# A change to a kernel

A Trainium2 kernel in raw Bass. Each change is traced through the code before it is run; then its result is given, and at the end why.

## The inputs

From the reference program:

~~~python
D_MODEL = 1024
BATCH = 1
SEQ = 1024
DEPTH = 2
HEAD_DIM = 64
N_MIXERS = 4
HEADS_PER_MIXER = D_MODEL // (N_MIXERS * HEAD_DIM)
GROUP_WIDTH = HEADS_PER_MIXER * HEAD_DIM
MIX_WIDTH = N_MIXERS * GROUP_WIDTH
BLOCK = 128
NORM_EPS = 1e-6
MLA_Q_RANK = 192
MLA_KV_RANK = 128
MLA_NOPE = 32
MLA_ROPE = 32
MLA_V = HEAD_DIM
ROPE_BASE = 10000.0
DILATED_PAIRS = ((128, 1), (512, 4), (2048, 16))
DIL_ALIGN = BLOCK * 16
SWA_WINDOW = 128
SWA_KV_HEADS = 2
SWA_GROUP = HEADS_PER_MIXER // SWA_KV_HEADS
N_GROUPS = 4
EXPERTS_PER_GROUP = 8
N_EXPERTS = N_GROUPS * EXPERTS_PER_GROUP
TOP_K = 2
D_EXPERT = 256
EXPERT_BLOCK = 128
IN_SPLITS = (MLA_Q_RANK, MLA_KV_RANK, MLA_ROPE, 3 * GROUP_WIDTH, 3 * GROUP_WIDTH, HEADS_PER_MIXER, GROUP_WIDTH, 2 * SWA_KV_HEADS * HEAD_DIM)
IN_WIDTH = sum(IN_SPLITS)
kernel_name = 'hybrid_headgroup_mla_dilated_fox_swa_hmoe'
_drawn_inputs = setup_inputs
def setup_inputs(seed: int = 0) -> dict:
    key = jax.random.key(seed)
    ks = jax.random.split(key, 20)
    def nrm(k, shape, scale):
        return jax.random.normal(k, shape, jnp.float32) * scale
    def gain(k, shape):
        return 1.0 + 0.02 * jax.random.normal(k, shape, jnp.float32)
    H = HEADS_PER_MIXER
    return {
        'x': nrm(ks[0], (BATCH, SEQ, D_MODEL), 1.0),
        'norm1_g': gain(ks[1], (DEPTH, D_MODEL)),
        'w_in': nrm(ks[2], (DEPTH, D_MODEL, IN_WIDTH), D_MODEL ** -0.5),
        'mla_gcq': gain(ks[3], (DEPTH, MLA_Q_RANK)),
        'mla_gckv': gain(ks[4], (DEPTH, MLA_KV_RANK)),
        'mla_wuq': nrm(ks[5], (DEPTH, MLA_Q_RANK, H * (MLA_NOPE + MLA_ROPE)), MLA_Q_RANK ** -0.5),
        'mla_wukv': nrm(ks[6], (DEPTH, MLA_KV_RANK, H * (MLA_NOPE + MLA_V)), MLA_KV_RANK ** -0.5),
        'qk_gq': gain(ks[7], (DEPTH, N_MIXERS, HEAD_DIM)),
        'qk_gk': gain(ks[8], (DEPTH, N_MIXERS, HEAD_DIM)),
        'fox_bf': 2.0 + 0.5 * jax.random.normal(ks[9], (DEPTH, H), jnp.float32),
        'sink': nrm(ks[10], (DEPTH, H), 0.5),
        'w_o': nrm(ks[11], (DEPTH, MIX_WIDTH, D_MODEL), 0.5 * MIX_WIDTH ** -0.5),
        'norm2_g': gain(ks[12], (DEPTH, D_MODEL)),
        'w_rg': nrm(ks[13], (DEPTH, D_MODEL, N_GROUPS), D_MODEL ** -0.5),
        'b_rg': nrm(ks[14], (DEPTH, N_GROUPS), 0.01),
        'w_re': nrm(ks[15], (DEPTH, D_MODEL, N_EXPERTS), D_MODEL ** -0.5),
        'b_re': nrm(ks[16], (DEPTH, N_EXPERTS), 0.01),
        'w1': nrm(ks[17], (DEPTH, N_EXPERTS, D_MODEL, D_EXPERT), D_MODEL ** -0.5),
        'w3': nrm(ks[18], (DEPTH, N_EXPERTS, D_MODEL, D_EXPERT), D_MODEL ** -0.5),
        'w2': nrm(ks[19], (DEPTH, N_EXPERTS, D_EXPERT, D_MODEL), D_EXPERT ** -0.5),
    }
def setup_inputs(seed=0):
    import zlib
    import numpy as np
    out = dict(_drawn_inputs(seed))
    spreads = {}
    factors = {'norm1_g': 2.763,
     'mla_gcq': 6.918,
     'mla_gckv': 5.742,
     'qk_gq': 3.596,
     'qk_gk': 4.575,
     'sink': 8.0}
    for name, (base, spread) in spreads.items():
        noise = np.random.default_rng([zlib.crc32(name.encode()), seed]).standard_normal(out[name].shape)
        drawn = base * np.exp(spread * noise) if base else spread * noise
        out[name] = jnp.asarray(drawn.astype(out[name].dtype))
    for name, factor in factors.items():
        out[name] = (out[name] * factor).astype(out[name].dtype)
    return out
~~~

## The kernel

This version passes the check below. Parts that the changes do not touch are left out, as marked.

~~~python
from contextlib import ExitStack
import concourse.bass as bass
from concourse import mybir
ALU = mybir.AluOpType
ACT = mybir.ActivationFunctionType
AX = mybir.AxisListType
F32 = mybir.dt.float32
I32 = mybir.dt.int32
U32 = mybir.dt.uint32
P = 128
EPS = 1e-6
NEG = -1e30
HD = 64
HEADS = 4
MIXERS = 4
NQR, NKV, NROPE, NNOPE = 192, 128, 32, 32
GW = HEADS * HD
CHUNKS = (352, 384, 384, 384, 388, 512)
AUG = HD + 2
# ... lines 20 to 22 left out
        self.sem, self.per_pass = sem, per_pass
    def at(self, done, k):
        return done * self.per_pass + k
def trunk(nc, ins, consts, scratch, out):
    x_in = ins["x"]
    _, SEQ, D = x_in.shape
    L = ins["w_in"].shape[0]
    NT = SEQ // P
    KT = D // P
    E = ins["w1"].shape[1]
    F = ins["w1"].shape[3]
    NG = ins["w_rg"].shape[2]
    PER = E // NG
    R = NG + E
# ... lines 37 to 45 left out
    with ctx:
        def sb(name, shape, dt=F32):
            return ctx.enter_context(nc.sbuf_tensor(name, shape, dt))
# ... lines 49 to 53 left out
        bank_pairs = [ctx.enter_context(nc.psum_tensor(f"banks{b}", [P, 1024], F32)) for b in range(4)]
        banks = [bank_pairs[b // 2][:, 512 * (b % 2):512 * (b % 2) + 512] for b in range(8)]
        ident = sb("ident", [P, P])
        ones = sb("ones", [P, P])
        w_lat = sb("w_lat", [P, 1024])
        upto = sb("upto", [P, P])
        before = sb("before", [P, P])
# ... lines 61 to 76 left out
        rs = sb("rs", [P, NT, 30])
        fg = sb("fg", [P, NT, HEADS])
        fox = sb("fox", [P, 4, NT, HEADS])
# ... lines 80 to 90 left out
        with nc.Block() as block:
            @block.sync
            def _(sp):
# ... lines 94 to 104 left out
            def _(dve):
# ... lines 106 to 118 left out
        s.NT = NT
        s.PER = PER
        s.R = R
        s.SEQ = SEQ
        s.bank_pairs = bank_pairs
        s.banks = banks
        s.base_row = base_row
        s.before = before
# ... lines 127 to 133 left out
        s.fox = fox
# ... lines 135 to 148 left out
        s.ones = ones
# ... lines 150 to 158 left out
        s.rs = rs
# ... lines 160 to 165 left out
        s.upto = upto
# ... lines 167 to 192 left out
def bcast(ap, shape):
    return ap.to_broadcast(shape)
def project_signals(s):
    sig = s.counted
    NT = s.NT
# ... lines 198 to 206 left out
    g.mm = sig("projected", 6 * NT)
# ... lines 208 to 221 left out
def project(nc, s, g, layer):
    P_, NT, KT = P, s.NT, s.KT
    D = s.D
# ... lines 225 to 238 left out
    bk = s.banks
    ins = s.ins
    def blockfn(block):
        @block.sync
        def _(sp):
# ... lines 244 to 254 left out
        def _(pe):
            def transpose_x(i, j):
                pe.wait_ge(g.x[j].sem, g.x[j].at(layer, 16 * (i + 1)))
                xs = x_t[j].rearrange("p (q k) -> p k q", k=KT)
                for k in range(KT):
                    mm = pe.transpose(bk[3 + k // 4][:, (k % 4) * P:(k % 4 + 1) * P], xs[:, k, :], s.ident[:, :])
                mm.then_inc(g.xT.sem, 1)
            def tile(i, j, last):
                t = 2 * i + j
                def chunk(c):
# ... lines 265 to 273 left out
                    for k in range(KT):
                        mm = pe.matmul(bk[b][:, 0:CHUNKS[c]], uT[j][:, k, :], w_ch[c][:, k, :],
                                       start=(k == 0), stop=(k == KT - 1))
                    mm.then_inc(g.mm.sem, 1)
# ... lines 278 to 284 left out
                for n, (a, b) in enumerate(((0, 128), (128, 192), (192, 320))):
                    mm = pe.transpose(bk[5][0:b - a, n * P:(n + 1) * P], lat[j][:, a:b], s.ident[:, :])
                mm.then_inc(g.lT.sem, 1)
# ... lines 288 to 303 left out
        def _(act):
# ... lines 305 to 315 left out
            for h in range(HEADS):
                tabs.append((s.gain_a[:, h, :], gq[0].partition_broadcast(P)))
                tabs.append((s.gain_a[:, HEADS + h, :], gk[0].partition_broadcast(P)))
# ... lines 319 to 336 left out
            def tile(i, j, last):
                t = 2 * i + j
                def evac(c):
                    n = 6 * j + c
                    b = n % 3
                    act.wait_ge(g.mm.sem, g.mm.at(layer, 6 * t + c + 1))
# ... lines 343 to 345 left out
                    elif c < 3:
                        dst = pm[1][:, t, (c - 1) * 384:c * 384]
                    elif c < 5:
# ... lines 349 to 351 left out
                    if c == 4:
                        nc.scalar.activation(s.fg[:, t, :], bk[b][:, 384:388], ACT.Copy,
                                             scale=s.rx[:, j, 2:3]).then_inc(g.mo.sem, 1)
                    nc.scalar.activation(dst, bk[b][:, 0:(384 if c == 4 else CHUNKS[c])], ACT.Copy,
# ... lines 356 to 371 left out
                for n in range(3):
                    q = 64 if n == 1 else P
                    nc.scalar.activation(latT[j][0:q, n, :], bk[5][0:q, n * P:(n + 1) * P], ACT.Copy,
# ... lines 375 to 377 left out
            nc.scalar.activation(s.junk[:, 1:2], s.eps[:, 0:1], ACT.Copy).then_inc(g.mo.sem, 3)
# ... lines 379 to 385 left out
        def _(dve):
            dve.wait_ge(g.small.sem, g.small.at(layer, g.small.per_pass))
            nc.vector.tensor_scalar(s.gain_qk[0:HD, 0:MIXERS], s.gain_raw[0:HD, 0:MIXERS], HD ** -0.5, None,
                                    ALU.mult)
# ... lines 390 to 393 left out
            def evac_x(i, j):
                t = 2 * i + j
                dve.wait_ge(g.x_rt.sem, g.x_rt.at(layer, t + 1))
                nc.vector.reciprocal(s.rx[:, j, 2:3], s.rx[:, j, 1:2]).then_inc(g.x_r.sem, 1)
                dve.wait_ge(g.xT.sem, g.xT.at(layer, t + 1))
                for half in range(2):
                    nc.vector.tensor_tensor(
                        uT[j][:, 4 * half:4 * half + 4, :], bk[3 + half][:, :].rearrange("p (k n) -> p k n", k=4),
                        bcast(s.gain1[:, 4 * half:4 * half + 4].unsqueeze(2), [P, 4, P]),
                        ALU.mult).then_inc(g.uT.sem, 1)
            def tile(i, j, last):
# ... lines 405 to 408 left out
                nc.vector.reciprocal(s.rl[:, j, 2, :], s.rl[:, j, 1, :]).then_inc(g.l_r.sem, 1)
                pa = pm[0][:, t, :]
                kva = bk[7][:, 0:384].rearrange("p (h c) -> p h c", h=HEADS)
                ka = pa[:, GW:2 * GW].rearrange("p (h c) -> p h c", h=HEADS)
                dve.wait_ge(g.am.sem, g.am.at(layer, t + 1))
                dve.wait_ge(g.l_r.sem, g.l_r.at(layer, t + 1))
                nc.vector.tensor_scalar(pa[:, 0:GW], bk[6][:, 0:GW], s.rl[:, j, 2, 0:1], None,
                                        ALU.mult).then_inc(g.ao.sem, 1)
                nc.vector.tensor_scalar(ka[:, :, 0:NNOPE], kva[:, :, 0:NNOPE], s.rl[:, j, 2, 1:2], None,
                                        ALU.mult).then_inc(g.ao.sem, 1)
                nc.vector.tensor_scalar(pa[:, 2 * GW:3 * GW].rearrange("p (h c) -> p h c", h=HEADS),
                                        kva[:, :, NNOPE:NNOPE + HD], s.rl[:, j, 2, 1:2], None,
                                        ALU.mult).then_inc(g.ao.sem, 1)
                nc.vector.tensor_tensor(ka[:, :, NNOPE:HD],
                                        bcast(lat[j][:, 320:352].unsqueeze(1), [P, HEADS, NROPE]),
                                        bcast(s.ones[:, 0:NROPE].unsqueeze(1), [P, HEADS, NROPE]),
                                        ALU.mult).then_inc(g.ao.sem, 1)
# ... lines 426 to 435 left out
        def _(pool):
            wait_alone(pool, s, g.small.sem, g.small.at(layer, g.small.per_pass))
            def tile(i, j):
# ... lines 439 to 441 left out
                qk = pm[0][:, t, 0:2 * GW]
                nc.gpsimd.tensor_tensor(sqb[:, 0:512], qk, qk, ALU.mult).then_inc(g.sq.sem, 1)
                wait_alone(pool, s, g.sq.sem, g.sq.at(layer, 4 * t + 1))
                nc.gpsimd.tensor_tensor(qk, qk, s.gain_a[:, :, :].rearrange("p h c -> p (h c)"),
                                        ALU.mult).then_inc(g.rope.sem, 1)
                hv = qk.rearrange("p (h c) -> p h c", c=HD)
                x1, x2 = hv[:, :, 32:48], hv[:, :, 48:64]
                co = bcast(s.cos_sin[:, 0, t, :].unsqueeze(1), [P, 8, 16])
                si = bcast(s.cos_sin[:, 1, t, :].unsqueeze(1), [P, 8, 16])
                wait_alone(pool, s, g.rope.sem, g.rope.at(layer, 7 * t + 1))
                for a, (u, v) in enumerate(((x1, co), (x2, si), (x2, co), (x1, si))):
                    nc.gpsimd.tensor_tensor(rot[:, a], u, v, ALU.mult).then_inc(g.rope.sem, 1)
                wait_alone(pool, s, g.rope.sem, g.rope.at(layer, 7 * t + 5))
                nc.gpsimd.tensor_tensor(x1, rot[:, 0], rot[:, 1], ALU.subtract).then_inc(g.rope.sem, 1)
                nc.gpsimd.tensor_tensor(x2, rot[:, 2], rot[:, 3], ALU.add).then_inc(g.rope.sem, 1)
                for m, reads in ((1, 3), (2, 6), (3, 7)):
                    w = 512 if m < 3 else 384
                    wait_alone(pool, s, g.mo.sem, g.mo.at(layer, 7 * t + reads + 3))
                    pq = pm[m][:, t, 0:w]
                    nc.gpsimd.tensor_tensor(sqb[:, 512 * m:512 * m + w], pq, pq, ALU.mult).then_inc(g.sq.sem, 1)
            with pool.Fori(0, NT // 2) as i:
                tile(i, 0)
                tile(i, 1)
# ... lines 465 to 488 stand in the diff
    issued, upto = [], 0
    for st in steps:
        ahead = AHEAD_WINDOW if st.window else AHEAD
        end = min(len(steps), st.i + ahead + 1)
        issued.append(list(range(upto, end)))
        upto = max(upto, end)
    return steps, issued
def qk_group(st):
    return st.k - 4 if st.pair + 1 < PAIRS and 4 <= st.k < 12 else None
def mix_half(st):
    return st.k - 2 if st.pair > 0 and st.k in (2, 3) else None
def plan_ring(steps):
    ring = [("qk", (0, q)) for q in range(8)]
    for st in steps:
        if mix_half(st) is not None:
# ... lines 504 to 510 stand in the diff
    sig = s.counted
    NT = s.NT
    steps, _ = plan_steps(NT)
    n = len(steps)
    groups = sum(len(st.blocks) for st in steps)
    g = Shared()
    g.rt = sig("head_roots_taken", 1)
    g.rsr = sig("head_scales_ready", 1)
    g.fxd = sig("fox_vector_steps", 3)
    g.fxa = sig("fox_scalar_steps", 3)
    g.fxp = sig("fox_summed", 1)
    g.fxo = sig("fox_cumulated", 2)
    g.causal = sig("causal_table_loaded", 16)
    g.bias = [sig(f"bias_table_loaded{j}", 16 * 4) for j in range(2)]
    g.wo = sig("w_o_loaded", 16)
    g.stage = sig("heads_scaled", 2 * HEADS * MIXERS + 2 * HEADS)
    g.qkt = sig("qk_transposed", 8 * PAIRS)
    g.qko = sig("qkT_ready", 8 * PAIRS)
    g.lg = sig("logits_done", n)
    g.mx = sig("logits_biased", n)
# ... lines 531 to 537 stand in the diff
    g.on = sig("heads_normalised", HEADS * MIXERS)
    g.ot = sig("mix_transposed", 2 * PAIRS)
    g.oo = sig("mixT_ready", 2 * PAIRS)
    return g
def attend(nc, s, g, layer):
    NT, SEQ = s.NT, s.SEQ
    bk, pm = s.banks, s.pm
    w = s.r_win
    steps, issued = plan_steps(NT)
    ring = plan_ring(steps)
    ring_at = {name: n for n, name in enumerate(ring)}
    kinds = [kind for kind, _ in ring]
    def cut(at, n, count):
        return [w[:, at + j * n:at + (j + 1) * n] for j in range(count)]
    qs = [a.rearrange("p (t c) -> p t c", c=AUG) for a in cut(0, 528, 2)]
    ks = [a.rearrange("p (t c) -> p t c", c=AUG) for a in cut(1056, 528, 2)]
    qT, kT = cut(2112, 1024, 4), cut(6208, 1024, 4)
    weights = w[:, 10304:13376]
    pT = cut(13376, 1024, 2)
    bias = cut(15424, 1024, 2)
    o_s = w[:, 17472:18496].rearrange("p (t c) -> p t c", c=P)
    negmax, den, sinkexp, rden = (
        w[:, 18496 + 32 * n:18528 + 32 * n].rearrange("p (a b) -> p a b", a=HEADS) for n in range(4))
# ... lines 561 to 563 left out
    neg_cum, pos_cum = s.cum[:, 1], s.cum[:, 0]
    def stages_done(pair, j):
        n = 2 * pair + j + 1
        return 2 * n + 2 * min(max(n - 2 * HEADS, 0), HEADS)
    def table(st):
        if st.window:
            return bias[st.j][:, 2 * P - st.nk:2 * P]
# ... lines 571 to 576 stand in the diff
            sp.dma_start(causal, s.consts["causal"]).then_inc(g.causal.sem, 16)
            for m in (1, 3):
                if m == 3:
                    sp.wait_ge(g.on.sem, g.on.at(layer, 2 * HEADS))
                    sp.dma_start(s.w_o, s.ins["w_o"][layer].rearrange("(k p) n -> p k n", p=P)).then_inc(g.wo.sem, 16)
                for h in range(HEADS):
                    if h >= 2 or m == 3:
                        pair = 2 * m + h // 2
                        sp.wait_ge(g.mx.sem, g.mx.at(layer, 2 * NT * pair))
                    src, n = (s.consts["dilated"][h], SEQ) if m == 1 else (s.consts["window"][h], 2 * P)
# ... lines 587 to 609 stand in the diff
                wait_alone(pe, s, g.stage.sem, g.stage.at(layer, stages_done(pair, j)))
                bank = bank_for(("qk", (pair, q)))
                for t in range(4):
                    mm = pe.transpose(bank[0:K, t * P:(t + 1) * P], (qs, ks)[a][j][:, 4 * half + t, 0:K],
                                      s.ident[:, :])
                mm.then_inc(g.qkt.sem, 1)
            def transpose_mix(pair, half):
                pe.wait_ge(g.on.sem, g.on.at(layer, 2 * pair + 2))
                bank = bank_for(("mix", (pair, half)))
                for t in range(4):
                    mm = pe.transpose(bank[:, t * P:(t + 1) * P], o_s[:, 4 * half + t, :], s.ident[:, :])
                mm.then_inc(g.ot.sem, 1)
            def logits(st):
                K = AUG if st.m == 2 else HD
                pe.wait_ge(g.qko.sem, g.qko.at(layer, 8 * st.pair + 4 * st.j + 4))
                used = {st.bank + c // 512 for c, _ in st.blocks}
                before = [x.i for x in steps[:st.i] if used & {x.bank + c // 512 for c, _ in x.blocks}]
                if before:
                    pe.wait_ge(g.mx.sem, g.mx.at(layer, before[-1] + 1))
                q = 2 * (st.pair % 2) + st.j
                for c, cw in st.blocks:
                    mm = pe.matmul(bk[st.bank + c // 512][:, 0:cw], qT[q][0:K, st.qb * P:(st.qb + 1) * P],
                                   kT[q][0:K, st.k0 + c:st.k0 + c + cw], start=True, stop=True)
                mm.then_inc(g.lg.sem, 1)
# ... lines 634 to 657 stand in the diff
                if mix_half(st) is not None:
                    transpose_mix(st.pair - 1, mix_half(st))
                if qk_group(st) is not None:
                    transpose_heads(st.pair + 1, qk_group(st))
                transpose_weights(st)
                if st.i > 0:
                    values(steps[st.i - 1])
            values(steps[-1])
            for half in range(2):
                transpose_mix(PAIRS - 1, half)
        @block.scalar
        def _(act):
            nc.scalar.activation(s.rs[:, :, :], s.ssq[:, :, :], ACT.Sqrt, scale=1.0 / HD,
                                 bias=s.eps[:, 0:1]).then_inc(g.rt.sem, 1)
            act.wait_ge(g.fxd.sem, g.fxd.at(layer, 1))
            nc.scalar.activation(s.fox[:, 1], s.fox[:, 0], ACT.Abs).then_inc(g.fxa.sem, 1)
            act.wait_ge(g.fxa.sem, g.fxa.at(layer, 1))
            nc.scalar.activation(s.fox[:, 1], s.fox[:, 1], ACT.Exp, scale=-1.0).then_inc(g.fxa.sem, 1)
            act.wait_ge(g.fxa.sem, g.fxa.at(layer, 2))
            nc.scalar.activation(s.fox[:, 2], s.fox[:, 1], ACT.Ln, bias=s.ones[:, 0:1]).then_inc(g.fxa.sem, 1)
            def exponentials(st):
                act.wait_ge(g.ng.sem, g.ng.at(layer, st.i + 1))
# ... lines 680 to 693 stand in the diff
                if st.window and st.k >= 2 * NT - 2:
                    nc.scalar.activation(sinkexp[:, st.slot, :], negmax[:, st.slot, :], ACT.Exp,
                                         bias=s.sink_b[:, st.head:st.head + 1]).then_inc(g.sk.sem, 1)
        @block.vector
        def _(dve):
# ... lines 699 to 717 stand in the diff
                for dst, col, r in ((qs[j], HD * h, 8 * m + h), (ks[j], GW + HD * kv, 8 * m + HEADS + kv)):
                    nc.vector.tensor_tensor(dst[:, :, 0:HD], pm[m][:, :, col:col + HD],
                                            bcast(s.rs[:, :, r:r + 1], [P, NT, HD]),
                                            ALU.mult).then_inc(g.stage.sem, 1)
                if m == 2:
                    nc.vector.tensor_copy(ks[j][:, :, HD:HD + 1], neg_cum[:, :, h:h + 1]).then_inc(g.stage.sem, 1)
                    nc.vector.tensor_copy(qs[j][:, :, HD + 1:AUG], pos_cum[:, :, h:h + 1]).then_inc(
                        g.stage.sem, 1)
            def evac_heads(pair, q):
                j, a, half = q // 4, q // 2 % 2, q % 2
                m = pair // 2
                K = AUG if m == 2 else HD
# ... lines 730 to 736 stand in the diff
                    dve.wait_ge(g.bias[st.j].sem,
                                g.bias[st.j].at(layer, 16 * (st.pair % 2 + 1) + (32 if st.window else 0)))
                wait_alone(dve, s, g.lg.sem, g.lg.at(layer, st.i + 1))
                behind = [x.i for x in steps[:st.i] if x.at < st.at + st.nk and st.at < x.at + x.nk]
# ... lines 741 to 747 stand in the diff
                dve.wait_ge(g.mx.sem, g.mx.at(layer, st.i + 1))
# ... lines 749 to 765 stand in the diff
                                        ALU.mult).then_inc(g.on.sem, 1)
# ... lines 767 to 778 stand in the diff
                for i in issued[st.i]:
                    bias_and_max(steps[i])
                if st.pair + 1 < PAIRS and st.k in (2, 3):
                    scale_head(st.pair + 1, st.k - 2)
                if mix_half(st) is not None:
# ... lines 784 to 789 stand in the diff
                    normalise(st.pair - 1, 1)
# ... lines 791 to 798 stand in the diff
    with eng.Fori(1, n - 1) as i:
        body(i)
    body(n - 1)
def first(i):
    return isinstance(i, int) and i == 0
def out_signals(s):
    sig = s.counted
    NT = s.NT
    half = 16 * NT // 2
    g = Shared()
    g.wr = sig("router_weights_loaded", 32)
    g.x = [sig(f"residual_loaded{j}", half) for j in range(2)]
    g.hs = [sig(f"h_stored{j}", half) for j in range(2)]
    g.xs = [sig(f"normed_stored{j}", half) for j in range(2)]
# ... lines 813 to 816 left out
    g.rt = sig("h_root_taken", NT)
# ... lines 818 to 824 left out
def out_route(nc, s, g, layer):
    NT, KT, D, R, NG = s.NT, s.KT, s.D, s.R, s.NG
    bk, pairs, ins = s.banks, s.bank_pairs, s.ins
# ... lines 828 to 839 left out
    with nc.Block() as block:
        @block.sync
        def _(sp):
# ... lines 843 to 862 left out
        def _(pe):
            def project_tile(i, j):
                t = 2 * i + j
                pe.wait_ge(g.mt.sem, g.mt.at(layer, t + 1))
                for c in range(2):
                    for k in range(KT):
                        mm = pe.matmul(bk[2 * j + c][:, :], mt[j][:, k, :], s.w_o[:, k, 512 * c:512 * c + 512],
                                       start=(k == 0), stop=(k == KT - 1))
                mm.then_inc(g.wo.sem, 1)
            def body(i):
                for j in range(2):
# ... lines 874 to 878 left out
                    for k in range(KT):
                        mm = pe.transpose(bk[4 + k // 4][:, (k % 4) * P:(k % 4 + 1) * P], xs[:, k, :], s.ident[:, :])
                    mm.then_inc(g.xt.sem, 1)
# ... lines 882 to 884 left out
                    for k in range(KT):
                        mm = pe.matmul(bk[6][:, 0:R], xnT[j][:, k, :], w_r[:, k, :], start=(k == 0),
                                       stop=(k == KT - 1))
                    mm.then_inc(g.lm.sem, 1)
# ... lines 889 to 894 left out
        def _(act):
            def body(i):
                for j in range(2):
# ... lines 898 to 904 left out
                    nc.scalar.activation(s.rx[:, j, 1:2], s.rx[:, j, 0:1], ACT.Sqrt,
                                         bias=s.eps[:, 0:1]).then_inc(g.rt.sem, 1)
                    act.wait_ge(g.r.sem, g.r.at(layer, t + 1))
                    nc.scalar.activation(xn_t[j], h_t[j], ACT.Copy, scale=s.rx[:, j, 2:3]).then_inc(g.xn.sem, 1)
            over_pairs(act, NP, body)
        @block.vector
        def _(dve):
            def stage_mix(i, j):
                nc.vector.tensor_scalar(mt[j], mixT[:, :, bass.ds((2 * i + j) * P, P)], 1.0, None,
                                        ALU.mult).then_inc(g.mt.sem, 1)
            def body(i):
                for j in range(2):
# ... lines 917 to 924 left out
                    dve.wait_ge(g.rt.sem, g.rt.at(layer, t + 1))
                    nc.vector.reciprocal(s.rx[:, j, 2:3], s.rx[:, j, 1:2]).then_inc(g.r.sem, 1)
                    dve.wait_ge(g.xt.sem, g.xt.at(layer, t + 1))
                    for half in range(2):
                        nc.vector.tensor_tensor(
                            xnT[j][:, 4 * half:4 * half + 4, :], bk[4 + half].rearrange("p (k n) -> p k n", k=4),
                            bcast(s.gain2[:, 4 * half:4 * half + 4].unsqueeze(2), [P, 4, P]),
                            ALU.mult).then_inc(g.xo.sem, 1)
# ... lines 933 to 939 left out
    sig = s.counted
# ... lines 941 to 946 left out
def route(nc, s, g, layer):
    NT, NG, PER, E = s.NT, s.NG, s.PER, s.E
    bk, lg, t_ = s.banks, s.lg, s.r_tile
    at = [0]
# ... lines 951 to 970 left out
    steps = 16 + 16 + 28
    with nc.Block() as block:
        g.v.per_pass = ROUTE_STEPS
        @block.vector
        def _(dve):
# ... lines 976 to 987 left out
            g.dg_at = link(v.tensor_tensor(dg, gl[:, :, 0:NG], bcast(gm[:, :, 0:1], [P, NT, NG]), ALU.subtract))
            link(v.tensor_copy(gif, gi[:, :, 0:1]))
            link(v.tensor_tensor(oh, bcast(s.iota[:, 0:NG].unsqueeze(1), [P, NT, NG]),
                                 bcast(gif, [P, NT, NG]), ALU.is_equal))
            link(v.tensor_scalar(oh, oh, -1.0, BIG, ALU.add, ALU.mult))
            for t in range(NT):
                link(v.tensor_tensor(masked[:, t, :].rearrange("p (g e) -> p g e", g=NG),
                                     lg[:, t, NG:NG + E].rearrange("p (g e) -> p g e", g=NG),
                                     bcast(oh[:, t, :].unsqueeze(2), [P, NG, PER]), ALU.add))
# ... lines 997 to 1029 left out
        def _(act):
# ... lines 1031 to 1035 left out
        def _(pe):
            pe.wait_ge(g.v.sem, g.v.at(layer, g.m_at))
            pe.matmul(bk[0][:, 0:NT * E], s.before[:, :], mm_.rearrange("p t e -> p (t e)"), start=True, stop=False)
            for t in range(NT - 1):
                mm = pe.matmul(bk[0][:, (t + 1) * E:NT * E], s.ones[:, :],
                               bcast(mm_[:, t:t + 1, :], [P, NT - 1 - t, E]), start=False, stop=(t == NT - 2))
            mm.then_inc(g.p.sem, 1)
            for t in range(NT):
                mm = pe.matmul(bk[1][:, 0:E], s.ones[:, :], mm_[:, t, :], start=(t == 0), stop=(t == NT - 1))
            mm.then_inc(g.p.sem, 1)
        @block.gpsimd
        def _(pool):
# ... lines 1048 to 1055 left out
def wait_alone(eng, s, sem, value):
    reg = s.wait_value[eng.engine]
    eng.reg_mov(reg, value)
    value = eng.snap(reg)
    eng.wait_ge(s.start_sets.sem, 1)
    eng.wait_ge(sem, value)
def expert_signals(s):
    sig = s.counted
    E, NT = s.E, s.NT
# ... lines 1065 to 1068 left out
    g.w2 = [sig(f"w2_loaded{j}", 8 * E) for j in range(2)]
# ... lines 1070 to 1084 left out
    g.st = [sig(f"layer_stored{j}", 8 * NT) for j in range(2)]
    return g
def experts(nc, s, g, layer, rnd):
    NT, KT, E, F, D = s.NT, s.KT, s.E, s.F, s.D
    bk, pairs, ins = s.banks, s.bank_pairs, s.ins
    w = s.r_proj
    at = [0]
# ... lines 1092 to 1095 left out
    w2 = [a.rearrange("p (k n) -> p k n", k=F // P) for a in pair_of(F // P * D)]
# ... lines 1097 to 1101 left out
    at[0] = 0
# ... lines 1103 to 1110 left out
    def count(eng):
        return eng.snap(s.rounds_done[eng.engine])
    def next_round(eng):
        eng.reg_add(s.rounds_done[eng.engine], s.rounds_done[eng.engine], 1)
    with nc.Block() as block:
        @block.sync
        def _(sp):
            done = count(sp)
            sp.dma_start(idx, table_r[rnd]).then_inc(g.ix.sem, 16)
            def body(i):
                for j in range(2):
# ... lines 1122 to 1130 left out
                    sp.dma_start(w2[j], ins["w2"][layer, e].rearrange("(k p) n -> p k n", p=P)).then_inc(
                        g.w2[j].sem, 16)
# ... lines 1133 to 1149 left out
        def _(pool):
# ... lines 1151 to 1171 left out
        def _(pe):
            done = count(pe)
            def transpose_tokens(i, j):
                pe.wait_ge(g.gx[j].sem, g.gx[j].at(done, 16 * (i + 1)))
                xs = xg[j].rearrange("p (q k) -> p k q", k=KT)
                for k in range(KT):
                    mm = pe.transpose(bk[k // 4][:, (k % 4) * P:(k % 4 + 1) * P], xs[:, k, :], s.ident[:, :])
                mm.then_inc(g.xt.sem, 1)
            def body(i):
                for j in range(2):
# ... lines 1182 to 1186 left out
                    for k in range(KT):
                        mm = pe.matmul(bk[2 + j][:, 0:2 * F], xT[j][:, k, :], w13[j][:, k, :], start=(k == 0),
                                       stop=(k == KT - 1))
                    mm.then_inc(g.hm.sem, 1)
# ... lines 1191 to 1193 left out
                    for k in range(F // P):
                        mm = pe.transpose(bk[4][:, k * P:(k + 1) * P], hid[j][:, k * P:(k + 1) * P], s.ident[:, :])
                    mm.then_inc(g.ht.sem, 1)
                    pe.wait_ge(g.ho.sem, g.ho.at(done, e + 1))
                    pe.wait_ge(g.w2[j].sem, g.w2[j].at(done, 16 * (i + 1)))
# ... lines 1199 to 1201 left out
                    for c in range(2):
                        for k in range(F // P):
                            mm = pe.matmul(bk[6 + c][:, :], hidT[j][:, k, :], w2[j][:, k, 512 * c:512 * c + 512],
                                           start=(k == 0), stop=(k == F // P - 1))
                    mm.then_inc(g.ym.sem, 1)
# ... lines 1207 to 1210 left out
        def _(act):
            done = count(act)
            def body(i):
                for j in range(2):
# ... lines 1215 to 1218 left out
                    nc.scalar.activation(hidT[j], bk[4][:, 0:F].rearrange("p (k n) -> p k n", n=P),
                                         ACT.Copy).then_inc(g.ho.sem, 1)
# ... lines 1221 to 1223 left out
                    nc.scalar.activation(y_t[j][:, 0:512], bk[6][:, :], ACT.Copy).then_inc(g.ya.sem, 1)
# ... lines 1225 to 1230 left out
        def _(dve):
            done = count(dve)
            def evac_tokens(i, j):
                e = 2 * i + j
                dve.wait_ge(g.xt.sem, g.xt.at(done, e + 1))
                for half in range(2):
                    nc.vector.tensor_tensor(
                        xT[j][:, 4 * half:4 * half + 4, :], bk[half].rearrange("p (k n) -> p k n", k=4),
                        bcast(s.gain2[:, 4 * half:4 * half + 4].unsqueeze(2), [P, 4, P]),
                        ALU.mult).then_inc(g.xo.sem, 1)
            def body(i):
                for j in range(2):
                    e = 2 * i + j
                    dve.wait_ge(g.sl.sem, g.sl.at(done, e + 1))
                    nc.vector.tensor_tensor(hid[j], sil[j], bk[2 + j][:, F:2 * F], ALU.mult).then_inc(g.hd.sem, 1)
# ... lines 1246 to 1264 left out
            for t in range(NT):
# ... lines 1266 to 1268 left out
                for k in range(2):
                    nc.vector.scalar_tensor_tensor(out=h_t[j], in0=yg[j][k], scalar=geff[:, 2 * t + k:2 * t + k + 1],
                                                   in1=h_t[j], op0=ALU.mult, op1=ALU.add).then_inc(g.ad.sem, 1)
# ... lines 1272 to 1274 left out
def tables(seq, experts_n):
    import numpy as np
    p = np.arange(P)
    nt = seq // P
# ... lines 1279 to 1283 left out
    mult = sum(((dist >= 0) & (dist <= w) & (dist % dl == 0)).astype(np.float64)
# ... lines 1285 to 1287 left out
    window = [np.where((near >= 0) & (near < P), -sl * near, NEG) for sl in slopes[:HEADS]]
# ... lines 1289 to 1323 left out
~~~

## The check

Each version is built for the chip and then run in the instruction-level simulator with its race detector on. The run must end, and the outputs must be finite and agree with the reference within bounds. A version can fail by a data race, a semaphore race, a deadlock, NaN or inf, wrong values, a read of memory that it has not written, or a refusal by the build. The simulator fills memory that was never written with NaN and refuses most reads of bytes that still belong to an earlier tile.

## Change 1, to the kernel above

~~~diff
--- before.py
+++ after.py
@@ -465,24 +465,31 @@
     with nc.Block() as block:
         blockfn(block)
 PAIRS = MIXERS * HEADS // 2
-AHEAD, AHEAD_WINDOW = 2, 4
+AHEAD, AHEAD_WINDOW = 2, 3
+RING = 3
 def key_span(m, qb):
     k0 = max(0, qb - 1) * P if m == 3 else 0
     return k0, (qb + 1) * P - k0
+def head_at(pair, k, nt):
+    return (k + (k >= nt) + pair) % 2
 class Step:
     def __init__(self, i, nt):
         self.i = i
         self.pair, k = i // (2 * nt), i % (2 * nt)
         self.k = k
         self.m = self.pair // 2
-        self.j = k % 2
-        self.qb = k // 2 if self.j == 0 else nt - 1 - k // 2
+        self.j = head_at(self.pair, k, nt)
+        self.qb = k // 2 if (k % 2 == 0) == (k < nt) else nt - 1 - k // 2
         self.head = 2 * (self.pair % 2) + self.j
         self.slot = self.head
         self.k0, self.nk = key_span(self.m, self.qb)
         self.window = self.m == 3
-        self.bank = i % 4 if self.window else 2 * (i % 2)
-        self.at = 256 * (i % 8) if self.window else 1024 * (i % 3)
+        if self.window:
+            self.bank, self.at = i % 3, 256 * (i % 12)
+        elif k % 2:
+            self.bank, self.at = 0, 1024 * (i // 2 % 2)
+        else:
+            self.bank, self.at = 2, 2048 + 512 * (i // 2 % 2)
         self.blocks = [(c, min(512, self.nk - c)) for c in range(0, self.nk, 512)]
 def plan_steps(nt):
     steps = [Step(i, nt) for i in range(2 * nt * PAIRS)]
@@ -504,7 +511,7 @@
             ring.append(("mix", (st.pair - 1, mix_half(st))))
         if qk_group(st) is not None:
             ring.append(("qk", (st.pair + 1, qk_group(st))))
-        ring += [("w", (st.i, c)) for c, _ in st.blocks]
+        ring += [("w2" if c else "w", st.i) for c, _ in st.blocks]
     ring += [("mix", (PAIRS - 1, half)) for half in range(2)]
     return ring
 def attend_signals(s):
@@ -531,7 +538,8 @@
     g.ng = sig("negmax_ready", n)
     g.ex = sig("weights_ready", n)
     g.pt = sig("weights_transposed", groups)
-    g.po = sig("weightsT_ready", groups)
+    g.po = sig("weightsT_ready", n)
+    g.pd = sig("weightsT_second_ready", groups - n)
     g.pv = sig("values_summed", n)
     g.sk = sig("sink_terms_ready", HEADS)
     g.dn = sig("denominators_ready", HEADS * (MIXERS + 1))
@@ -571,6 +579,10 @@
         return (bias[st.j] if st.m == 1 else causal)[:, SEQ - st.nk:SEQ]
     def last_group(st):
         return sum(len(x.blocks) for x in steps[:st.i + 1])
+    def seconds(st):
+        return last_group(st) - st.i - 1
+    def ring_bank(name):
+        return 3 + ring_at[name] % RING
     with nc.Block() as block:
         @block.sync
         def _(sp):
@@ -587,23 +599,13 @@
                     sp.dma_start(bias[h % 2][:, 0:n], src).then_inc(g.bias[h % 2].sem, 16)
         @block.tensor
         def _(pe):
-            pe.wait_ge(g.fxd.sem, g.fxd.at(layer, 3))
-            ls = s.fox[:, 3]
-            pe.matmul(bk[6][:, 0:NT * HEADS], s.upto[:, :], ls.rearrange("p t h -> p (t h)"),
-                      start=True, stop=False)
-            for t in range(NT - 1):
-                left = NT - 1 - t
-                mm = pe.matmul(bk[6][:, (t + 1) * HEADS:NT * HEADS], s.ones[:, :],
-                               bcast(ls[:, t:t + 1, :], [P, left, HEADS]),
-                               start=False, stop=(t == NT - 2))
-            mm.then_inc(g.fxp.sem, 1)
             def bank_for(name):
                 n = ring_at[name]
-                if n >= 2:
-                    kind = kinds[n - 2]
-                    sem = {"qk": g.qko, "w": g.po, "mix": g.oo}[kind]
-                    wait_alone(pe, s, sem.sem, sem.at(layer, kinds[:n - 1].count(kind)))
-                return bk[4 + n % 2]
+                if n >= RING:
+                    kind = kinds[n - RING]
+                    sem = {"qk": g.qko, "w": g.po, "w2": g.pd, "mix": g.oo}[kind]
+                    wait_alone(pe, s, sem.sem, sem.at(layer, kinds[:n - RING + 1].count(kind)))
+                return bk[ring_bank(name)]
             def transpose_heads(pair, q):
                 j, a, half = q // 4, q // 2 % 2, q % 2
                 K = AUG if pair // 2 == 2 else HD
@@ -634,24 +636,36 @@
             def transpose_weights(st):
                 pe.wait_ge(g.ex.sem, g.ex.at(layer, st.i + 1))
                 for c, cw in st.blocks:
-                    bank = bank_for(("w", (st.i, c)))
+                    bank = bank_for(("w2" if c else "w", st.i))
                     for b in range(0, cw, P):
                         at = st.at + c + b
                         mm = pe.transpose(bank[:, b:b + P], weights[:, at:at + P], s.ident[:, :])
                     mm.then_inc(g.pt.sem, 1)
             def values(st):
-                pe.wait_ge(g.po.sem, g.po.at(layer, last_group(st)))
+                pe.wait_ge(g.po.sem, g.po.at(layer, st.i + 1))
                 if st.pair > 0 and st.k < 2:
-                    pe.wait_ge(g.on.sem, g.on.at(layer, 2 * st.pair - 1 + st.j))
+                    pe.wait_ge(g.on.sem, g.on.at(layer, 2 * st.pair - 1 + st.k))
                 v0 = 384 + HD * (st.head // 2) if st.window else 2 * GW + HD * st.head
                 for b in range(0, st.nk, P):
+                    if b == 512:
+                        pe.wait_ge(g.pd.sem, g.pd.at(layer, seconds(st)))
                     mm = pe.matmul(bk[6 + st.j][:, st.qb * HD:(st.qb + 1) * HD], pT[st.i % 2][:, b:b + P],
                                    pm[st.m][:, (st.k0 + b) // P, v0:v0 + HD], start=(b == 0),
                                    stop=(b == st.nk - P))
                 mm.then_inc(g.pv.sem, 1)
-            pe.wait_ge(g.fxo.sem, g.fxo.at(layer, 2))
             for q in range(8):
                 transpose_heads(0, q)
+            pe.wait_ge(g.fxd.sem, g.fxd.at(layer, 3))
+            ls = s.fox[:, 3]
+            pe.matmul(bk[6][:, 0:NT * HEADS], s.upto[:, :], ls.rearrange("p t h -> p (t h)"),
+                      start=True, stop=False)
+            for t in range(NT - 1):
+                left = NT - 1 - t
+                mm = pe.matmul(bk[6][:, (t + 1) * HEADS:NT * HEADS], s.ones[:, :],
+                               bcast(ls[:, t:t + 1, :], [P, left, HEADS]),
+                               start=False, stop=(t == NT - 2))
+            mm.then_inc(g.fxp.sem, 1)
+            pe.wait_ge(g.fxo.sem, g.fxo.at(layer, 2))
             for st in steps:
                 for i in issued[st.i]:
                     logits(steps[i])
@@ -680,14 +694,13 @@
                 x = weights[:, st.at:st.at + st.nk]
                 nc.scalar.activation(x, x, ACT.Exp, bias=negmax[:, st.slot, st.qb:st.qb + 1],
                                      accum_out=den[:, st.slot, st.qb:st.qb + 1]).then_inc(g.ex.sem, 1)
+            for i in issued[0]:
+                exponentials(steps[i])
             for st in steps:
-                for n, (c, cw) in enumerate(st.blocks):
-                    if st.i == 0:
-                        for i in issued[0]:
-                            exponentials(steps[i])
-                    act.wait_ge(g.pt.sem, g.pt.at(layer, last_group(st) - len(st.blocks) + n + 1))
-                    nc.scalar.activation(pT[st.i % 2][:, c:c + cw], bk[4 + ring_at[("w", (st.i, c))] % 2][:, 0:cw],
-                                         ACT.Copy).then_inc(g.po.sem, 1)
+                n = st.blocks[0][1]
+                act.wait_ge(g.pt.sem, g.pt.at(layer, last_group(st) - len(st.blocks) + 1))
+                nc.scalar.activation(pT[st.i % 2][:, 0:n], bk[ring_bank(("w", st.i))][:, 0:n],
+                                     ACT.Copy).then_inc(g.po.sem, 1)
                 if st.i > 0:
                     for i in issued[st.i]:
                         exponentials(steps[i])
@@ -699,19 +712,8 @@
             for j in range(2):
                 nc.vector.memset(qs[j][:, :, HD:HD + 1], 1.0)
                 nc.vector.memset(ks[j][:, :, HD + 1:HD + 2], 1.0)
-            dve.wait_ge(g.rt.sem, g.rt.at(layer, 1))
-            nc.vector.reciprocal(s.rs[:, :, :], s.rs[:, :, :]).then_inc(g.rsr.sem, 1)
             nc.vector.tensor_tensor(s.fox[:, 0], s.fg[:, :, :], bcast(s.fox_b[:, :].unsqueeze(1), [P, NT, HEADS]),
                                     ALU.add).then_inc(g.fxd.sem, 1)
-            dve.wait_ge(g.fxa.sem, g.fxa.at(layer, 3))
-            dve.wait_ge(g.fxd.sem, g.fxd.at(layer, 1))
-            nc.vector.tensor_scalar(s.fox[:, 3], s.fox[:, 0], 0.0, None, ALU.min).then_inc(g.fxd.sem, 1)
-            dve.wait_ge(g.fxd.sem, g.fxd.at(layer, 2))
-            nc.vector.tensor_tensor(s.fox[:, 3], s.fox[:, 3], s.fox[:, 2], ALU.subtract).then_inc(g.fxd.sem, 1)
-            dve.wait_ge(g.fxp.sem, g.fxp.at(layer, 1))
-            flat = bk[6][:, 0:NT * HEADS].rearrange("p (t h) -> p t h", h=HEADS)
-            nc.vector.tensor_copy(pos_cum, flat).then_inc(g.fxo.sem, 1)
-            nc.vector.tensor_scalar(neg_cum, flat, -1.0, None, ALU.mult).then_inc(g.fxo.sem, 1)
             def scale_head(pair, j):
                 m, h = pair // 2, 2 * (pair % 2) + j
                 kv = pair % 2 if m == 3 else h
@@ -730,7 +732,7 @@
                 dve.wait_ge(g.qkt.sem, g.qkt.at(layer, 8 * pair + q + 1))
                 nc.vector.tensor_scalar(
                     (qT, kT)[a][2 * (pair % 2) + j][0:K, 512 * half:512 * half + 512],
-                    bk[4 + ring_at[("qk", (pair, q))] % 2][0:K, :],
+                    bk[ring_bank(("qk", (pair, q)))][0:K, :],
                     s.gain_qk[0:K, MIXERS * a + m:MIXERS * a + m + 1], None, ALU.mult).then_inc(g.qko.sem, 1)
             def bias_and_max(st):
                 if st.k < 2 and st.m in (1, 3):
@@ -741,7 +743,8 @@
                 ahead_of = [x for x in range(len(steps)) if st.i in issued[x]][0]
                 if behind and behind[-1] >= ahead_of:
                     wait_alone(dve, s, g.pt.sem, g.pt.at(layer, last_group(steps[behind[-1]])))
-                banks = s.bank_pairs[st.bank // 2][:, 512 * (st.bank % 2):512 * (st.bank % 2) + st.nk]
+                col = 512 * (st.bank % 2)
+                banks = s.bank_pairs[st.bank // 2][:, col:col + st.nk]
                 nc.vector.tensor_tensor_reduce(out=weights[:, st.at:st.at + st.nk], in0=banks, in1=table(st),
                                                scale=1.0, scalar=-3e38, op0=ALU.add, op1=ALU.max,
                                                accum_out=s.rowmax[:, st.i % 2:st.i % 2 + 1]).then_inc(g.mx.sem, 1)
@@ -749,17 +752,23 @@
                 floor = s.sink_b[:, st.head:st.head + 1] if st.window else s.never[:, 0:1]
                 nc.vector.tensor_scalar(negmax[:, st.slot, st.qb:st.qb + 1], s.rowmax[:, st.i % 2:st.i % 2 + 1],
                                         floor, -1.0, ALU.max, ALU.mult).then_inc(g.ng.sem, 1)
-            def normalise(pair, j):
+            def second_group(st):
+                c, cw = st.blocks[1]
+                dve.wait_ge(g.pt.sem, g.pt.at(layer, last_group(st)))
+                nc.vector.tensor_copy(pT[st.i % 2][:, c:c + cw],
+                                      bk[ring_bank(("w2", st.i))][:, 0:cw]).then_inc(g.pd.sem, 1)
+            def normalise(pair, turn):
+                j = head_at(pair, 2 * NT - 2 + turn, NT)
                 m, h = pair // 2, 2 * (pair % 2) + j
                 slot = h
-                dve.wait_ge(g.pv.sem, g.pv.at(layer, 2 * NT * (pair + 1) - 1 + j))
+                dve.wait_ge(g.pv.sem, g.pv.at(layer, 2 * NT * (pair + 1) - 1 + turn))
                 if m == 3:
-                    dve.wait_ge(g.sk.sem, g.sk.at(layer, h + 1))
+                    dve.wait_ge(g.sk.sem, g.sk.at(layer, 2 * (pair % 2) + turn + 1))
                     nc.vector.tensor_tensor(den[:, slot, :], den[:, slot, :], sinkexp[:, slot, :],
                                             ALU.add).then_inc(g.dn.sem, 1)
-                    dve.wait_ge(g.dn.sem, g.dn.at(layer, dn_done(pair, j) - 1))
+                    dve.wait_ge(g.dn.sem, g.dn.at(layer, dn_done(pair, turn) - 1))
                 nc.vector.reciprocal(rden[:, slot, :], den[:, slot, :]).then_inc(g.dn.sem, 1)
-                dve.wait_ge(g.dn.sem, g.dn.at(layer, dn_done(pair, j)))
+                dve.wait_ge(g.dn.sem, g.dn.at(layer, dn_done(pair, turn)))
                 nc.vector.tensor_tensor(o_s[:, :, HD * j:HD * (j + 1)],
                                         bk[6 + j][:, :].rearrange("p (t c) -> p t c", c=HD),
                                         bcast(rden[:, slot, :].unsqueeze(2), [P, NT, HD]),
@@ -767,12 +776,23 @@
             def evac_mix(pair, half):
                 dve.wait_ge(g.ot.sem, g.ot.at(layer, 2 * pair + half + 1))
                 nc.vector.tensor_copy(mixT[:, pair, 512 * half:512 * half + 512],
-                                      bk[4 + ring_at[("mix", (pair, half))] % 2]).then_inc(g.oo.sem, 1)
+                                      bk[ring_bank(("mix", (pair, half)))]).then_inc(g.oo.sem, 1)
+            dve.wait_ge(g.rt.sem, g.rt.at(layer, 1))
+            nc.vector.reciprocal(s.rs[:, :, :], s.rs[:, :, :]).then_inc(g.rsr.sem, 1)
             dve.wait_ge(g.rsr.sem, g.rsr.at(layer, 1))
             scale_head(0, 0)
             scale_head(0, 1)
             for q in range(8):
                 evac_heads(0, q)
+            dve.wait_ge(g.fxa.sem, g.fxa.at(layer, 3))
+            dve.wait_ge(g.fxd.sem, g.fxd.at(layer, 1))
+            nc.vector.tensor_scalar(s.fox[:, 3], s.fox[:, 0], 0.0, None, ALU.min).then_inc(g.fxd.sem, 1)
+            dve.wait_ge(g.fxd.sem, g.fxd.at(layer, 2))
+            nc.vector.tensor_tensor(s.fox[:, 3], s.fox[:, 3], s.fox[:, 2], ALU.subtract).then_inc(g.fxd.sem, 1)
+            dve.wait_ge(g.fxp.sem, g.fxp.at(layer, 1))
+            flat = bk[6][:, 0:NT * HEADS].rearrange("p (t h) -> p t h", h=HEADS)
+            nc.vector.tensor_copy(pos_cum, flat).then_inc(g.fxo.sem, 1)
+            nc.vector.tensor_scalar(neg_cum, flat, -1.0, None, ALU.mult).then_inc(g.fxo.sem, 1)
             dve.wait_ge(g.causal.sem, g.causal.at(layer, 16))
             dve.wait_ge(g.fxo.sem, g.fxo.at(layer, 2))
             for st in steps:
@@ -784,6 +804,8 @@
                     evac_mix(st.pair - 1, mix_half(st))
                 if qk_group(st) is not None:
                     evac_heads(st.pair + 1, qk_group(st))
+                if len(st.blocks) > 1:
+                    second_group(st)
                 if st.k == 2 * NT - 1:
                     normalise(st.pair, 0)
                 if st.pair > 0 and st.k == 0:
@@ -791,8 +813,8 @@
             normalise(PAIRS - 1, 1)
             for half in range(2):
                 evac_mix(PAIRS - 1, half)
-def dn_done(pair, j):
-    n = 2 * pair + j + 1
+def dn_done(pair, turn):
+    n = 2 * pair + turn + 1
     return n + max(n - 3 * HEADS, 0)
 def over_pairs(eng, n, body):
     body(0)
~~~

### Trace

1. Hunks in order.
   - Constants and `Step`: window lookahead 3, `RING = 3`, `head_at`, new `j`, `qb`, `bank`, `at`.
   - `plan_ring`: names become `("w", i)` and `("w2", i)`.
   - Signals: `g.po` counts n, new `g.pd` counts groups − n.
   - Helpers `seconds`, `ring_bank` (banks 3 to 5).
   - Tensor queue: the fox matmuls on `bk[6]` move behind `transpose_heads(0, q)`; `bank_for` looks back 3; `values` waits on `g.po`, `g.pd`, `g.on` by `st.k`.
   - Scalar queue: copies only the first block.
   - Vector queue: fox and root steps move; `second_group` copies the second block; `normalise` takes `turn`; evacuations read `ring_bank`.

2. Step table, NT = 8, 16 steps a pair, n = 128. Even k gives qb 0,1,2,3 for k = 0..6 and 3,2,1,0 for k = 8..14. Odd k gives 7,6,5,4 and then 4,5,6,7. For pair 0, `head_at` gives j = 0 on even k < 8 and on odd k > 8: qb 0..3 then 4..7. j = 1 takes 7..4 then 3..0. Each head meets every qb once; an odd pair swaps the heads. Even steps have nk ≤ 512 and one block. Odd ones have nk 640 to 1024 and two blocks outside the window mixer.

3. Does the `weights` layout fit 3072 columns? Odd steps sit at 0 or 1024, up to 2048; even ones at 2048 or 2560, up to 3072. Window slots end at 256·12 = 3072. It fits.

4. Is a `weights` slot overwritten while its transposes still read it? The reuse distance is 4 and `ahead_of` is i − 2, so the `g.pt` wait in `bias_and_max` is skipped. `wait_alone(dve, s, g.lg.sem, ...)` for step i remains. The tensor queue issues `logits(i)` in its step i − 2, after `transpose_weights(i - 4)`. The Trainium skill's TensorE page says matmuls start and complete in program order, so `g.lg` covers those transposes. Boundary: step 96 at [0,256) meets step 93 at [0,896), transposed before `logits(96)` in step 94. Step 99 meets 93 too and 100 meets 95, issued in steps 96 and 97. Window reuse is 12. Closed.

5. Logits banks. Odd steps write banks 0 and 1, even ones bank 2, window ones i % 3. `before` is built from bank sets, so step 3 waits `g.mx` ≥ 2, step 97 (bank 1) waits for step 95, step 98 (bank 2) for 94, step 99 for 96. Step i's predecessor was reduced in the vector queue's step i − 4 or so, with nothing circular. `banks` for bank 2 spans at most columns 0:512 of its pair, so ring bank 3 is untouched.

6. Ring order. `plan_ring` appends mix, qk, then w, w2 per step; the tensor queue issues in that order. `bank_for` waits on `kinds[:n - RING + 1].count(kind)`, which is entry n − 3's own ordinal. Each kind has one evacuating queue: `g.po` scalar only; `g.pd`, `g.qko`, `g.oo` vector only, each in ring order. Thus no wait can be met by a foreign increment, and a bank is rewritten only after its reader. With banks 3, 4, 5 apart from 0–2 and 6–7, no two engines share one unordered.

7. Could the ring wait on something from its own step? The largest step has three entries (qk, w, w2 or mix, w, w2). w2 of k = 5 looks back to w of k = 4; w5 to qk of k = 4; qk5 to w2 of k = 3. All belong to earlier steps. At k = 16, w16 looks to w14. No cycle arises here.

8. Counts: 48 two-block steps (8 in each of 6 pairs), groups = 176, so `g.pd` has 48 a pass. `seconds(st)` = last_group − i − 1: 1 at step 1, 48 at step 95. Scalar's wait `last_group(st) - len(st.blocks) + 1` names the first block's `g.pt`. `second_group` waits `last_group(st)`. Both agree with one increment per block.

9. `pT[st.i % 2]`: can the vector copy land while `values(st - 2)` reads it? `values(st - 2)` is issued in tensor step st − 1, ahead of `transpose_weights(st)`, whose `g.pt` both copiers await. Reading side: `values` waits `g.po` ≥ i + 1, then at `b == 512` waits `g.pd`; every two-block nk passes b = 512. Closed.

10. Queue cycles. Vector step st: `bias_and_max`, scale, mix, heads, `second_group`, then `normalise`. At k = 15, `normalise(pair, 0)` waits `g.pv` for step k = 14, issued in tensor step 15 after transposes 15, needing only `second_group(13)` and earlier. `values` of the next pair at k = 0 waits `g.on` ≥ 2·pair − 1, met by that turn 0; k = 1 waits 2·pair, met by `normalise(pair - 1, 1)` at vector step k = 0. That one waits `values(15)`, in tensor step 16, needing `second_group(15)`, already past. Scalar runs exponentials 0,1,2 first, then each copy followed by `issued`; `ex(st)` precedes the copy of st, and `issued[96]` = 98, 99 follows copy 96. All progress.

11. Does `normalise` pick the right head? Turn 0 uses k = 14: for pair p, j = (p + 1) % 2, the head whose last step is 14, and the next pair's k = 0 has (p + 1) % 2, the same bank 6 + j. Turn 1 matches likewise. `sinkexp` is increment-counted by turn, so `2 * (pair % 2) + turn + 1` fits the order k = 14, 15; `negmax` for that head is complete by then. `dn_done` is 14 for pair 6, turn 0: add then reciprocal, 12 + 2. Good.

12. Moved start-up. Vector: fox add (`g.fxd` 1), root reciprocal, heads, eight evacuations, then fox. Tensor: eight transposes, then `g.fxd` 3, matmuls into `bk[6]`, then `g.fxo` 2 before any values write bank 6. Scalar posts `g.rt` first and needs only `g.fxd` 1. Pair 0 has K = 64 and reads no `cum`; pair 4's copies follow the `g.fxo` wait.

13. Bias tables: the reload waits `g.mx` ≥ 16·pair and k < 2 still visits both j, so each `bias[st.j]` is awaited before use. `qT` for an odd pair's k = 0 is j = 1, waiting 8·pair + 8, reached at k = 11; the logits issue from k = 14.

14. Legality: `second_group` is a vector copy, fp32, PSUM to SBUF, at most 512 columns, which is allowed. One extra semaphore is added; the total is left out but the printed lists are below the 256 on the core, of which some are reserved.

15. No suspicion stays open. The riskiest new access is the vector copy into `pT` beside the scalar copy, closed by `g.pt` at `last_group(st)` and by the `g.pd` wait at `b == 512`. The forecast is that the check is passed.

Verdict before the run: it passes the check (chance of passing: 90 in 100).

### Result

The version passed the check.

## Why change 1 passed

A near version failed with a data race:

~~~text
PsumBankConflict: PSUM bank conflict (core 0): DVE READ(banks0) and the earlier PE WRITE(banks0) both use PSUM bank 0, partitions 0-31, and nothing orders them: the earlier instruction is PE instruction #1788 and engine DVE is only synchronized with PE instructions through #1784.
Prior Instruction I-5231 :  PE Matmult wait:S[logits_biased]>=R[PE_tmp_5214] out=[dt.float32@banks0_set+256:[[1024, 128], [1, 256]]] in=[dt.float32@r_win_set+7616:[[19232, 64], [1, 256]], dt.float32@r_win_set+3648:[[19232, 64], [1, 128]]] start_tensor_calc=True stop_tensor_calc=True tile_size=(64, 128) tile_position=(0, 0)  update:S[logits_done]++1
[cut]
~~~

From that version to this one (the hunks that bear on the fault; one other is left out):

~~~diff
--- before.py
+++ after.py
@@ -486,9 +486,9 @@
         self.window = self.m == 3
         if self.window:
-            self.bank, self.col, self.at = i // 2 % 3, 256 * (i % 2), 256 * (i % 12)
+            self.bank, self.at = i % 3, 256 * (i % 12)
         elif k % 2:
-            self.bank, self.col, self.at = 0, 0, 1024 * (i // 2 % 2)
+            self.bank, self.at = 0, 1024 * (i // 2 % 2)
         else:
-            self.bank, self.col, self.at = 2, 0, 2048 + 512 * (i // 2 % 2)
+            self.bank, self.at = 2, 2048 + 512 * (i // 2 % 2)
         self.blocks = [(c, min(512, self.nk - c)) for c in range(0, self.nk, 512)]
 def plan_steps(nt):
@@ -584,6 +584,4 @@
     def ring_bank(name):
         return 3 + ring_at[name] % RING
-    def place(st, c):
-        return st.bank + c // 512, st.col
     with nc.Block() as block:
         @block.sync
@@ -627,14 +625,11 @@
                 K = AUG if st.m == 2 else HD
                 pe.wait_ge(g.qko.sem, g.qko.at(layer, 8 * st.pair + 4 * st.j + 4))
-                used = {place(st, c) for c, _ in st.blocks}
-                if st.window and st.i - 6 < 2 * NT * 6:
-                    used = {(bank, 256 * n) for bank, _ in used for n in range(2)}
-                before = [x.i for x in steps[:st.i] if used & {place(x, c) for c, _ in x.blocks}]
+                used = {st.bank + c // 512 for c, _ in st.blocks}
+                before = [x.i for x in steps[:st.i] if used & {x.bank + c // 512 for c, _ in x.blocks}]
                 if before:
                     pe.wait_ge(g.mx.sem, g.mx.at(layer, before[-1] + 1))
                 q = 2 * (st.pair % 2) + st.j
                 for c, cw in st.blocks:
-                    bank, col = place(st, c)
-                    mm = pe.matmul(bk[bank][:, col:col + cw], qT[q][0:K, st.qb * P:(st.qb + 1) * P],
+                    mm = pe.matmul(bk[st.bank + c // 512][:, 0:cw], qT[q][0:K, st.qb * P:(st.qb + 1) * P],
                                    kT[q][0:K, st.k0 + c:st.k0 + c + cw], start=True, stop=True)
                 mm.then_inc(g.lg.sem, 1)
@@ -749,5 +744,5 @@
                 if behind and behind[-1] >= ahead_of:
                     wait_alone(dve, s, g.pt.sem, g.pt.at(layer, last_group(steps[behind[-1]])))
-                col = 512 * (st.bank % 2) + st.col
+                col = 512 * (st.bank % 2)
                 banks = s.bank_pairs[st.bank // 2][:, col:col + st.nk]
                 nc.vector.tensor_tensor_reduce(out=weights[:, st.at:st.at + st.nk], in0=banks, in1=table(st),
~~~

The easiest place to break was the window mixer's logits banks. Up to three steps' logits stand there unread, since `logits` for step i + 3 waits for step i's reduction, and the vector queue's `tensor_tensor_reduce` reads one while the tensor queue writes others.

Two lines keep it right. `self.bank, self.at = i % 3, 256 * (i % 12)` gives neighbouring steps different banks. `used = {st.bank + c // 512 for c, _ in st.blocks}` counts any earlier user of the whole bank, so `logits` waits on `g.mx` for its last reader. Step 102 uses bank 0 and step 103 bank 1; the next user of bank 0, step 105, waits for `g.mx` 103.

The near version paired steps: `self.bank, self.col, self.at = i // 2 % 3, 256 * (i % 2), ...`. Its failing write, 256 columns at `banks0_set+256` with offsets 7616 and 3648, decodes to pair 6, j = 1, qb 4, which is step 103. As 103 − 6 is not below 96, `used` held only (0, 256), and the wait reached just step 97. The vector read can only be step 102's, in the other half of bank 0: the reads through step 97 are waited for, and step 103's own read waits for this write. Nothing ordered the two.

The rule is in the message and in the Trainium skill's PSUM page: two engines' accesses to one bank and quadrant need ordering, even at disjoint columns.

On a chip. No chip run of this version is shown, and a pass in the simulator leaves that open.

The trace in hindsight. Step 5 decided it: it takes `before` from bank sets and recounts the waits of steps 3, 97, 98 and 99, all correct. Step 6 does the same for ring banks 3 to 5. The closing step names the `pT` copies as the riskiest access instead; that is a ranking, and the near run shows the logits banks are where a close variant failed.

Step 4 is false in "step 96 at [0,256)": step 96 has k = 0 and qb = 0, so `key_span` gives nk = 128 and it covers [0,128). It still meets step 93 at [0,896), so the conclusion stands.

Step 7 is wrong in "At k = 16": k ends at 15, and the step meant is step 16, with k = 0 of pair 1. Its look-back to step 14 is right.

Step 13 is false for pair 7 in "the logits issue from k = 14": pair 6 is a window pair with lookahead 3, so `issued[109]` holds step 112 and its logits issue at k = 13. That is still after k = 11, so the conclusion stands.

The pass settles, for the simulator, the moved start-up order and the queue-cycle question of steps 10 and 12.

To carry over. When PSUM logits steps are repacked or looked ahead further, check that each tensor write waits for the last vector read of the whole bank, not only of its own columns.
